# A change to a kernel

A Trainium2 kernel in raw Bass. Each change is traced through the code before it is run; then its result is given, and at the end why.

## The inputs

From the reference program:

~~~python
D_MODEL = 1024
BATCH = 1
SEQ = 1024
DEPTH = 1
SSM_D_INNER = D_MODEL
SSM_HEAD_DIM = 64
SSM_HEADS = SSM_D_INNER // SSM_HEAD_DIM
SSM_GROUPS = 4
SSM_STATE = 128
SSM_CONV = 4
SSM_CHUNK = 128
SSM_CONV_DIM = SSM_D_INNER + 2 * SSM_GROUPS * SSM_STATE
ATT_D = D_MODEL
ATT_HEAD_DIM = 64
ATT_HEADS = ATT_D // ATT_HEAD_DIM
ATT_BLOCK = 128
RMS_EPS = 1e-6
IN_SPLITS = (SSM_D_INNER, SSM_CONV_DIM, SSM_HEADS, ATT_D, ATT_D, ATT_D, ATT_HEADS, ATT_D, D_MODEL, D_MODEL)
IN_COLS = SSM_D_INNER + SSM_CONV_DIM + SSM_HEADS + 4 * ATT_D + ATT_HEADS + 2 * D_MODEL
CONV_CH = D_MODEL // 2
CONV_WIDTH = 31
DA_HEADS = 4
DA_HEAD_DIM = 64
DA_V_DIM = 2 * DA_HEAD_DIM
ATTN_W = DA_HEADS * DA_V_DIM
N_BRANCH = 2
COL_CONV = 2 * CONV_CH
COL_Q = DA_HEADS * 2 * DA_HEAD_DIM
COL_K = DA_HEADS * 2 * DA_HEAD_DIM
COL_V = ATTN_W
COL_GATE = N_BRANCH * D_MODEL
IN_COLS_2 = COL_CONV + COL_Q + COL_K + COL_V + COL_GATE
N_GROUPS = 4
EXPERTS_PER_GROUP = 8
TOP_K_IN_GROUP = 2
Q_BLOCK = 128
def setup_inputs(seed=0):
    out = dict(first_inputs(seed))
    for name, value in second_inputs(seed + 1).items():
        if name != "x":
            out[name + "_2"] = value
    return out
def setup_inputs(seed=0):
    import zlib
    import numpy as np
    out = dict(_drawn_inputs(seed))
    spreads = {}
    factors = {'conv_dw_b_2': 3.686,
     'conv_ln_b_2': 6.175,
     'q_norm_g_2': 3.197,
     'k_norm_g_2': 3.254,
     'lambda_q1_2': 3.608,
     'lambda_k1_2': 8.0,
     'b_router_group_2': 3.933,
     'b_router_expert_2': 7.66}
    for name, (base, spread) in spreads.items():
        noise = np.random.default_rng([zlib.crc32(name.encode()), seed]).standard_normal(out[name].shape)
        drawn = base * np.exp(spread * noise) if base else spread * noise
        out[name] = __import__('jax').numpy.asarray(drawn.astype(out[name].dtype))
    for name, factor in factors.items():
        out[name] = (out[name] * factor).astype(out[name].dtype)
    return out
~~~

## The kernel

This version passes the check below. Parts that the changes do not touch are left out, as marked.

~~~python
from contextlib import ExitStack
import concourse.bass as bass
from concourse import mybir
F32 = mybir.dt.float32
F32R = mybir.dt.float32r
BF16 = mybir.dt.bfloat16
I32 = mybir.dt.int32
U32 = mybir.dt.uint32
ACT = mybir.ActivationFunctionType
ALU = mybir.AluOpType
AX = mybir.AxisListType
P = 128
SEQ = 1024
D = 1024
TT = SEQ // P
KC = D // P
BANK = 512
EPS = 1e-6
HEADS, HD = 16, 64
GROUPS, STATE, CONV = 4, 128, 4
# ... lines 21 to 30 left out
DH, DHD = 4, 64
# ... lines 32 to 37 left out
NG, EPG = 4, 8
NE = NG * EPG
# ... lines 40 to 42 left out
NBLK = NE + EXTRA
EMPTY = 4096
NEG = -1e30
REGION = 8192
class Steps:
    def __init__(self, eng, sem, base=0):
        self.eng, self.sem, self.base, self.n = eng, sem, base, 0
# ... lines 50 to 58 left out
        self.nc, self.ctx = nc, ctx
# ... lines 60 to 66 left out
        self.before = sb("before", [P, P])
# ... lines 68 to 74 left out
        self.slot_row = ints[:, 256:256 + NBLK]
# ... lines 76 to 90 left out
    def at(self, region, offset, size):
        a = region * REGION + offset
        return self.arena[:, a:a + size]
# ... lines 94 to 99 left out
    def sem(self, ctx, name):
        s = ctx.enter_context(self.nc.semaphore(name))
        ctx.callback(lambda: self.nc.gpsimd.sem_clear(s))
        return s
# ... lines 104 to 109 left out
        block = ctx.enter_context(nc.Block())
        @block.vector
        def _(dve):
            nc.vector.memset(zero, 0.0)
        @block.gpsimd
        def _(pool):
            for m, v in ((c.ident, 0.0), (c.ones, 1.0), (c.upto, 1.0), (c.before, 1.0),
                         (c.identb, 0.0), (c.maskb, 0.0), (c.maskTb, 0.0)):
                pool.memset(m[:], v).then_inc(filled, 1)
            pool.wait_ge(filled, 7)
            one = [[-1, P]]
            up = [[1, P]]
            for m in (c.ident, c.identb):
                pool.affine_select(out=m[:], in_=m[:], compare_op=ALU.not_equal, fill=1.0, base=0,
                                   pattern=one, channel_multiplier=1).then_inc(shaped, 1)
            pool.affine_select(out=c.upto[:], in_=c.upto[:], compare_op=ALU.is_ge, fill=0.0, base=0,
                               pattern=up, channel_multiplier=-1).then_inc(shaped, 1)
            pool.affine_select(out=c.before[:], in_=c.before[:], compare_op=ALU.is_gt, fill=0.0,
                               base=0, pattern=up, channel_multiplier=-1).then_inc(shaped, 1)
            pool.affine_select(out=c.maskb[:], in_=c.maskb[:], compare_op=ALU.is_ge, fill=NEG,
                               base=0, pattern=one, channel_multiplier=1).then_inc(shaped, 1)
            pool.affine_select(out=c.maskTb[:], in_=c.maskTb[:], compare_op=ALU.is_ge, fill=NEG,
                               base=0, pattern=[[0, 4], [1, P]], channel_multiplier=-1)\
                .then_inc(shaped, 1)
            pool.wait_ge(shaped, 6)
def phase_norm_T(c, name, src, dst, xn, gain_dram, src_dram=None, background=None):
# ... lines 136 to 138 left out
    with ExitStack() as ctx:
        loaded = [c.sem(ctx, f"{name}_loaded{t}") for t in range(2)]
# ... lines 141 to 145 left out
        block = ctx.enter_context(nc.Block())
# ... lines 147 to 150 left out
        def _(sp):
            with nc.allow_non_contiguous_dma(reason="a gain vector by chunks"):
                sp.dma_start(gain, gain_dram.rearrange("(k p) -> p k", p=P))\
                    .then_inc(loaded[0], 16)
            if src_dram is not None:
                rows = src_dram.rearrange("(t p) d -> p t d", p=P)
                for t in range(2):
                    sp.dma_start(srcv[:, 4 * t:4 * t + 4, :], rows[:, 4 * t:4 * t + 4, :])\
                        .then_inc(loaded[t], 16)
            if background is not None:
                background(sp)
        @block.scalar
        def _(act):
            for g in range(NG2 + 1):
                for t in range(2 * g, 2 * g + 2) if g < NG2 else ():
                    if src_dram is not None and t % 4 == 0:
                        act.wait_ge(loaded[t // 4], 32 if t == 0 else 16)
                    nc.scalar.activation(xnv[:, t, :], srcv[:, t, :], ACT.Square,
                                         accum_out=ss[:, t:t + 1]).then_inc(squared, 1)
                if g:
                    act.wait_ge(meaned, g)
                    nc.scalar.activation(two(rstd, g - 1), two(rstd, g - 1), ACT.Sqrt)\
                        .then_inc(rooted, 1)
# ... lines 174 to 202 left out
        def _(pe):
            for n in range(2 * TT):
                t, h = divmod(n, 2)
                pe.wait_ge(ready, t + 1)
                if n >= 8:
                    pe.wait_ge(placed, n - 7)
                for k in range(4):
                    kk = 4 * h + k
                    mm = nc.tensor.transpose(c.ps[:, n % 8, k * P:(k + 1) * P],
                                             xnv[:, t, kk * P:(kk + 1) * P], c.ident[:])
                mm.then_inc(turned, 1)
# ... lines 214 to 225 left out
        W = TT * n2
# ... lines 227 to 231 left out
        self.loaded, self.logits = c.sem(ctx, "dec_loaded"), c.sem(ctx, "dec_logits")
# ... lines 233 to 255 left out
        V, dve, W = self.nc.vector, self.nc.vector, self.st.then_wait
# ... lines 257 to 300 left out
        V, W = self.nc.vector, self.st.then_wait
# ... lines 302 to 351 left out
        V, d = self.nc.vector, self.decays
# ... lines 353 to 359 left out
class ForgetSums:
# ... lines 361 to 363 left out
        self.parts = [r[0:HEADS, :] for r in c.rounded("dec_run", 1, 4 * SEQ, SEQ)]
        self.turned, self.step = c.sem(ctx, "fs_turned"), c.sem(ctx, "fs_step")
        self.stored = c.sem(ctx, "fs_stored")
# ... lines 367 to 378 left out
    def aside(self, n, tapped, by_act, by_vec, moved):
        V, W = self.nc.vector, self.st.then_wait
        high, low = self.parts
# ... lines 382 to 421 left out
        block = ctx.enter_context(nc.Block())
        @block.scalar
        def _(act):
            act.sem_inc(y_diag, 4)
            act.sem_inc(state, 1)
            act.sem_inc(y_off, 1)
            with act.Fori(0, TT) as i:
                act.wait_ge(state, i + 1)
                for dst, src in ((bTc.rearrange("p (g s) -> p g s", g=4), bcv[:, 0:4, bass.ds(i * P, P)]),
                                 (cTc.rearrange("p (g s) -> p g s", g=4), bcv[:, 4:8, bass.ds(i * P, P)]),
                                 (btok, tokv[:, bass.ds(i, 1), D:D + 512].rearrange("p a n -> p (a n)"))):
                    nc.scalar.activation(dst, src, ACT.Identity).then_inc(staged, 1)
                for g in range(GROUPS):
                    act.wait_ge(spread, i * 4 + (g + 5))
                    act.wait_ge(y_diag, i * 4 + (g + 3))
                    for r in range(HPG):
                        h = g * HPG + r
                        x = nc.scalar.activation(dec[g % 2][:, r * P:(r + 1) * P],
                                                 c.ps[:, 1 + g % 2, r * P:(r + 1) * P], ACT.Exp,
                                                 bias=d.ncs[:, bass.ds(i * HEADS + h, 1)])
                    x.then_inc(decayed, 1)
        @block.gpsimd
        def _(pool):
            pool.sem_inc(spread, 4)
            with pool.Fori(0, TT) as i:
                for g in range(GROUPS):
                    pool.wait_ge(spread, i * 4 + (g + 3))
                    nc.gpsimd.tensor_tensor(
                        decayed_in[g % 2].rearrange("p (r l) -> p r l", r=HPG),
                        c.upto[:].unsqueeze(1).to_broadcast([P, HPG, P]),
                        d.dta[:, bass.ds(i * HEADS + g * HPG, HPG)].unsqueeze(2)
                        .to_broadcast([P, HPG, P]), ALU.mult).then_inc(laid, 1)
                pool.wait_ge(summed, i + 1)
                nc.gpsimd.tensor_tensor(
                    hv(skipped), hv(tokv[:, bass.ds(i, 1), 0:D].rearrange("p a n -> p (a n)")),
                    d.skip.unsqueeze(2).to_broadcast([P, HEADS, HD]), ALU.mult).then_inc(skip, 1)
# ... lines 458 to 540 left out
def convolve_tap(dve, x, taps, bias, src, acc, tapped):
    n = taps.shape[2]
    b, back = divmod(x, n)
# ... lines 544 to 550 left out
def phase_dense(c, name, jobs, region, aside=None, trailing=0, move=(), made_by=None, gated_by=(),
# ... lines 552 to 554 left out
    raw = [c.at(region, u * 2 * BANK, 2 * BANK).rearrange("p (k n) -> p k n", k=2) for u in range(2)]
# ... lines 556 to 562 left out
    before = lambda n, act: TT * sum(1 for x in on_act[:n] if x == act)
    splits = [n for n, j in enumerate(jobs) if j[2] in ("split", "split_T")]
    with ExitStack() as ctx:
        kept = {n: c.sem(ctx, f"{name}_kept{n}") for n in splits}
# ... lines 567 to 576 left out
        block = ctx.enter_context(nc.Block())
# ... lines 578 to 583 left out
        def _(sp):
            for u in range(NS // 2):
                j, k = steps[2 * u]
                if u >= 2:
                    sp.wait_ge(w_low, 2 * (u - 1))
                sp.dma_start(raw[u % 2], jobs[j][1][:, k:k + 2, :]).then_inc(wload[u % 2], 16)
                if k == 4 and j - 1 in splits:
                    store(sp, j - 1)
                if fetch is not None and u in fetch:
                    fetch[u](sp)
            if at_end is not None:
                at_end(sp, kept)
            for m in splits[-1:]:
                store(sp, m)
            for m in splits:
                sp.wait_ge(kept[m], 32)
        @block.gpsimd
        def _(pool):
            if fill is not None:
                fill(pool, by_vec, kept)
# ... lines 604 to 727 left out
def phase_turn(c, name, src, dst, gate=None, groups=0, gain_dram=None, gain_times=1.0, width=D):
# ... lines 729 to 737 left out
    with ExitStack() as ctx:
        loaded, squared = c.sem(ctx, f"{name}_loaded"), c.sem(ctx, f"{name}_squared")
# ... lines 740 to 742 left out
        block = ctx.enter_context(nc.Block())
        halves = n_k // 4
        @block.sync
        def _(sp):
            if gain_dram is not None:
                with nc.allow_non_contiguous_dma(reason="a gain vector by chunks"):
                    g = gain_dram.rearrange("(k p) -> p k", p=P)
                    if g.shape[1] == 1 and n_k > 1:
                        for k in range(n_k):
                            sp.dma_start(gain[:, k:k + 1], g).then_inc(loaded, 16)
                    else:
                        sp.dma_start(gain, g).then_inc(loaded, 16)
        loads = 0 if gain_dram is None else (16 * n_k if gain_dram.shape[0] == P else 16)
        @block.scalar
        def _(act):
            if groups:
                for t in range(TT):
                    if gate is not None:
                        act.wait_ge(gated, t + 1)
                    for g in range(groups):
                        nc.scalar.activation(dst[:, t * width + g * gw:t * width + (g + 1) * gw],
                                             sv[:, t, g * gw:(g + 1) * gw], ACT.Square,
                                             accum_out=ss[:, t * ng + g:t * ng + g + 1])\
                            .then_inc(squared, 1)
                act.wait_ge(step, 1)
                nc.scalar.activation(rstd, rstd, ACT.Sqrt).then_inc(rooted, 1)
        @block.vector
        def _(dve):
# ... lines 771 to 784 left out
            if gain_dram is not None:
                dve.wait_ge(loaded, loads)
                if gain_times != 1.0:
                    V.tensor_scalar(gain, gain, gain_times, None, ALU.mult).then_inc(loaded, 16)
                    dve.wait_ge(loaded, loads + 16)
# ... lines 790 to 801 left out
        def _(pe):
            for n in range(halves * TT):
                t, h = divmod(n, halves)
                if groups:
                    pe.wait_ge(ready, t + 1)
                elif gate is not None:
                    pe.wait_ge(gated, t + 1)
                if n >= 8:
                    pe.wait_ge(placed, n - 7)
                for k in range(4):
                    mm = nc.tensor.transpose(c.ps[:, n % 8, k * P:(k + 1) * P],
                                             sv[:, t, (4 * h + k) * P:(4 * h + k + 1) * P],
                                             c.ident[:])
                mm.then_inc(turned, 1)
SPLIT = 48
class Heads:
# ... lines 818 to 830 left out
    def load_a(self, sp, att, h):
        rows = lambda n, a0, a1: att[n][h * HD + a0:h * HD + a1, :]
# ... lines 833 to 835 left out
        at = P - SPLIT
# ... lines 837 to 840 left out
    def load_b(self, sp, att, h):
        rows = lambda n, a0, a1: att[n][h * HD + a0:h * HD + a1, :]
# ... lines 843 to 849 left out
def phase_forget_attention(c, att, heads, sums_dram, inverse_dram, shift_dram):
# ... lines 851 to 860 left out
    VW = 3 * HD
    vh, vl = ([c.named(f"fa_v{n}{s}", 5, (2 * s + n) * TT * VW, TT * VW, F32R)
               .rearrange("p (t n) -> p t n", t=TT) for s in range(2)] for n in range(2))
    low = [c.named(f"fa_pl{s}", 5, 4 * TT * VW + s * BANK, BANK, F32R) for s in range(4)]
# ... lines 865 to 871 left out
    with ExitStack() as ctx:
# ... lines 873 to 883 left out
        block = ctx.enter_context(nc.Block())
        @block.sync
        def _(sp):
# ... lines 887 to 912 left out
            def keep_sums(h):
                sp.wait_ge(summed, 2 * h + 2)
                sp.dma_start(sums_dram[h:h + 1, :], c.small[row_of(h), 0:SEQ]).then_inc(sums_kept, 16)
# ... lines 916 to 918 left out
            def spread_inverse(h):
# ... lines 920 to 925 left out
                sp.dma_start(rinv[h // 2 % 2][rows_of(h), :],
                             inverse_dram[h:h + 1, :].to_broadcast([HD, SEQ])).then_inc(inverse_in, 16)
# ... lines 928 to 946 left out
        def _(pool):
            for s in range(2):
                nc.gpsimd.memset(f32(vh[s][:, :, HD:2 * HD]), 1.0).then_inc(filled, 1)
                nc.gpsimd.memset(f32(vl[s][:, :, HD:2 * HD]), 0.0).then_inc(filled, 1)
            for h in range(HEADS):
                for i, (g, j) in enumerate(TILES):
                    x = NT * h + i
                    w = BANK - max(0, j - 4 * g) * P
                    pool.wait_ge(rounded, x + 1)
                    if x >= 4:
                        pool.wait_ge(valued, x - 3)
                    nc.gpsimd.tensor_tensor(low[x % 4][:, 0:w], prob[x % 3][:, 0:w],
                                            f32(high[x % 4][:, 0:w]), ALU.subtract).then_inc(lowered, 1)
# ... lines 960 to 1087 left out
        def _(dve):
# ... lines 1089 to 1110 left out
            def norm(p):
                dve.wait_ge(inverse_in, 32 * (p + 1))
                ys = out[:, p * SEQ:(p + 1) * SEQ]
                V.tensor_tensor(ys, ys, rinv[p % 2], ALU.mult).then_inc(normed, 1)
# ... lines 1115 to 1137 left out
def phase_out_norm(c, merged, w_high, w_low, x_dram, post_dram, x1, x1_dram, gain_dram, dst, tmp):
    nc = c.nc
    mv = merged.rearrange("p (k s) -> p k s", k=KC)
    xv = x1.rearrange("p (t d) -> p t d", t=TT)
    dv = dst.rearrange("p (k s) -> p k s", k=KC)
    part = [c.rounded(f"on_m{s}", tmp, 2 * s * D, D) for s in range(2)]
    xn = [c.at(tmp, 4 * D + s * D, D) for s in range(2)]
# ... lines 1145 to 1151 left out
    with ExitStack() as ctx:
        S = lambda n: c.sem(ctx, "on_" + n)
        loaded, params = S("loaded"), S("params")
        m_high, m_low, product = S("m_high"), S("m_low"), S("product")
        squared, meaned, rooted, inverted = S("squared"), S("meaned"), S("rooted"), S("inverted")
        scaled, added = S("scaled"), S("added")
        squared2, meaned2, rooted2, inverted2 = S("squared2"), S("meaned2"), S("rooted2"), S("inverted2")
        ready, turned, placed = S("ready"), S("turned"), S("placed")
        kept = S("kept")
        block = ctx.enter_context(nc.Block())
        @block.sync
        def _(sp):
            rows = x_dram.rearrange("(t p) d -> p t d", p=P)
            to = x1_dram.rearrange("(t p) d -> p t d", p=P)
            sp.dma_start(post, bcast(post_dram, D)).then_inc(params, 16)
            with nc.allow_non_contiguous_dma(reason="a gain vector by chunks"):
                sp.dma_start(gain, gain_dram.rearrange("(k p) -> p k", p=P)).then_inc(params, 16)
            for t in range(2):
                sp.dma_start(xv[:, 4 * t:4 * t + 4, :], rows[:, 4 * t:4 * t + 4, :]).then_inc(loaded, 16)
            for t in range(TT):
                sp.wait_ge(added, t + 1)
                sp.dma_start(to[:, t, :], xv[:, t, :]).then_inc(kept, 16)
            sp.wait_ge(kept, 16 * TT)
# ... lines 1175 to 1208 left out
        def _(act):
# ... lines 1210 to 1214 left out
            def first_square(t):
                act.wait_ge(product, t + 1)
                if t:
                    act.wait_ge(added, t)
# ... lines 1219 to 1222 left out
            def second_square(t):
                act.wait_ge(added, t + 1)
# ... lines 1225 to 1244 left out
        def _(dve):
            V = nc.vector
            def low(t):
# ... lines 1248 to 1250 left out
            def residual(t):
# ... lines 1252 to 1262 left out
                if t % 4 == 0:
                    dve.wait_ge(loaded, 32)
                V.tensor_tensor(xv[:, t, :], xv[:, t, :], scaled_, ALU.add).then_inc(added, 1)
# ... lines 1266 to 1295 left out
        block = ctx.enter_context(nc.Block())
        @block.sync
        def _(sp):
            sp.dma_start(raw_taps[0:CW, 0:CCH], dw_w).then_inc(params, 16)
            with nc.allow_non_contiguous_dma(reason="a bias vector by chunks"):
                sp.dma_start(c.tap_bias2, dw_b.rearrange("(b p) -> p b", p=P)).then_inc(params, 16)
            sp.wait_ge(params, 32)
        @block.tensor
        def _(pe):
            pe.wait_ge(params, 32)
            for b in range(NB):
                mm = nc.tensor.transpose(c.ps[:, 7, b * CW:(b + 1) * CW],
                                         raw_taps[0:CW, b * P:(b + 1) * P], c.ident[0:CW, 0:CW])
            mm.then_inc(turned, 1)
        @block.vector
        def _(dve):
            dve.wait_ge(turned, 1)
            nc.vector.tensor_copy(c.taps2.rearrange("p b j -> p (b j)"), c.ps[:, 7, 0:NB * CW])
# ... lines 1314 to 1340 left out
        V = self.nc.vector
# ... lines 1342 to 1363 left out
class Lambdas:
# ... lines 1365 to 1367 left out
        self.rows = c.small[:, 200:200 + 4 * DHD].rearrange("p (j n) -> p j n", j=4)
        self.prod = c.small[:, 456:456 + 2 * DHD].rearrange("p (j n) -> p j n", j=2)
        self.params = c.sem(ctx, "da_params")
    def load(self, sp, q_g, k_g, lambdas):
        with self.nc.allow_non_contiguous_dma(reason="two gain vectors"):
# ... lines 1373 to 1376 left out
            for j, l in enumerate(lambdas):
                sp.dma_start(self.rows[:, j, :], bcast(l, DHD)).then_inc(self.params, 16)
def phase_diff_attention(c, q_tok, k_tok, lam, v, o, q_region, k_region):
# ... lines 1380 to 1383 left out
    parts = [c.named(n, r, 0, DH * SEQ, F32R, 2) for n, r in (("da_k", k_region), ("da_q", q_region))]
# ... lines 1385 to 1402 left out
    with ExitStack() as ctx:
        S = lambda n: c.sem(ctx, "da_" + n)
        lam_step, lam_dots, lam_exped = S("lam_step"), S("lam_dots"), S("lam_exped")
        laid, high, low = S("laid"), S("high"), S("low")
# ... lines 1407 to 1409 left out
        summed, stored = S("summed"), S("stored")
        block = ctx.enter_context(nc.Block())
        @block.tensor
        def _(pe):
            def lay(x):
                t, j = divmod(x, 2)
                if x >= 8:
                    pe.wait_ge(low, x - 7)
# ... lines 1418 to 1452 left out
            def values(n):
                h, t = UNITS[n]
                if n >= 2:
                    pe.wait_ge(stored, n - 1)
# ... lines 1457 to 1465 left out
            pe.wait_ge(low, NP)
# ... lines 1467 to 1510 left out
        def _(dve):
# ... lines 1512 to 1518 left out
            for x in range(NP):
# ... lines 1520 to 1522 left out
                V.scalar_tensor_tensor(out=by_head(parts[j][1])[:, :, at],
                                       in0=c.ps[:, x % 8, :].rearrange("p (h s) -> p h s", h=DH),
                                       scalar=gain[:, 1 - j:2 - j], in1=f32(by_head(parts[j][0])[:, :, at]),
                                       op0=ALU.mult, op1=ALU.subtract).then_inc(low, 1)
# ... lines 1527 to 1538 left out
            def combine(n):
# ... lines 1540 to 1542 left out
                if n >= 4:
                    dve.wait_ge(stored, n - 3)
# ... lines 1545 to 1553 left out
            def store(n):
                h, t = UNITS[n]
                dve.wait_ge(summed, n + 1)
                V.tensor_scalar(ov[:, t, h * DV:(h + 1) * DV], c.ps[:, 2 + n % 2, 0:DV],
                                rinv[n % 4][:, 0:1], None, ALU.mult).then_inc(stored, 1)
# ... lines 1559 to 1568 left out
class TurnedHeads:
# ... lines 1570 to 1577 left out
        self.loaded, self.squared, self.summed, self.meaned = (
            S("loaded"), S("squared"), S("summed"), S("meaned"))
        self.rooted, self.inverted, self.scaled = S("rooted"), S("inverted"), S("scaled")
        self.gained, self.turned, self.placed = S("gained"), S("turned"), S("placed")
    def load(self, sp, gain):
        with self.nc.allow_non_contiguous_dma(reason="a gain vector"):
            sp.dma_start(self.gain, gain.rearrange("(p a) -> p a", a=1)).then_inc(self.loaded, 16)
# ... lines 1585 to 1594 left out
    def on_vector(self, n):
        V = self.nc.vector
# ... lines 1597 to 1603 left out
        elif n == 4:
            V.wait_ge(self.summed, TT)
            V.tensor_scalar(rstd, rstd, 1.0 / DV, EPS, ALU.mult, ALU.add).then_inc(self.meaned, 1)
            V.wait_ge(self.loaded, 16)
# ... lines 1608 to 1634 left out
class ChannelNorm:
    NB = CCH // P
    def __init__(self, c, ctx, acc, mean, rstd, sq, at):
        self.c, self.nc, self.at = c, c.nc, at
# ... lines 1639 to 1642 left out
        self.params, self.convolved, self.meaned, self.kept = (
            S("params"), S("convolved"), S("meaned"), S("kept"))
# ... lines 1645 to 1658 left out
    def mean_on_tensor(self, pe, by_act, by_vec):
# ... lines 1660 to 1662 left out
        pe.wait_ge(self.kept, 1)
# ... lines 1664 to 1668 left out
    def on_scalar(self, n):
        act = self.nc.scalar
        n -= self.at
        if n == 1:
            act.wait_ge(self.meaned, 1)
            act.activation(self.mean, self.c.ps[:, 0:2, :].rearrange("p b n -> p (b n)"),
                           ACT.Identity, scale=-1.0 / CCH).then_inc(self.kept, 1)
# ... lines 1676 to 1688 left out
    def on_vector(self, n):
        V = self.nc.vector
        n -= self.at
        if n in (1, 2):
            V.wait_ge(self.kept, 1)
# ... lines 1694 to 1708 left out
def phase_out_route(c, merged, w_high, w_low, x1_dram, x2, gain_dram, xn_dram, keep_dram, w_group,
# ... lines 1710 to 1713 left out
    xv = x2.rearrange("p (t d) -> p t d", t=TT)
    mv = merged.rearrange("p (k s) -> p k s", k=KC)
    part = [c.rounded(f"or_m{s}", region, 4 * D + 2 * s * D, D) for s in range(2)]
    xn = [c.at(region, s * D, D) for s in range(2)]
# ... lines 1718 to 1725 left out
    def take(n, parts=P):
# ... lines 1727 to 1755 left out
    wrapped = take(NBLK)
# ... lines 1757 to 1761 left out
    with ExitStack() as ctx:
# ... lines 1763 to 1765 left out
        added, kept, stored = S("added"), S("kept"), [S("stored0"), S("stored1")]
# ... lines 1767 to 1772 left out
        block = ctx.enter_context(nc.Block())
        @block.vector
        def _(dve):
# ... lines 1776 to 1779 left out
            ts = lambda o, a, x, y, op0, op1: W(V.tensor_scalar(o, a, x, y, op0, op1))
            def low(t):
# ... lines 1782 to 1784 left out
            def residual(t):
# ... lines 1786 to 1788 left out
                V.tensor_tensor(xv[:, t, :], flat(2 * (t % 2)), xv[:, t, :], ALU.add)\
                    .then_inc(added, 1)
# ... lines 1791 to 1865 left out
            W(V.scalar_tensor_tensor(out=below, in0=blocks, scalar=float(P), in1=no_block, op0=ALU.mult,
                                     op1=ALU.add))
            W(V.tensor_tensor_scan(upto, ones_e, blocks, 0.0, ALU.mult, ALU.add))
            W(V.scalar_tensor_tensor(out=k2, in0=upto, scalar=float(P), in1=below, op0=ALU.mult,
                                     op1=ALU.subtract))
            W(V.scalar_tensor_tensor(out=one, in0=ranks, scalar=float(P), in1=bt(k2), op0=ALU.is_ge,
# ... lines 1872 to 1875 left out
            W(V.scalar_tensor_tensor(out=t3(dest_f, 2), in0=eidx[:, :, 0:2].rearrange("p t j -> p j t"),
                                     scalar=float(P), in1=t3(dest_f, 2), op0=ALU.mult, op1=ALU.add))
            W(V.tensor_copy(c.dest, dest_f))
            ts(c.place_no, c.dest, P - 1, None, ALU.bitwise_and, ALU.bypass)
            ts(c.block_no, c.dest, 7, None, ALU.arith_shift_right, ALU.bypass)
# ... lines 1881 to 1884 left out
            ts(s2, e2, 1.0, None, ALU.add, ALU.bypass)
# ... lines 1886 to 1897 left out
            tt(cmp_, bl(bno, NE), bt(upto, EXTRA), ALU.is_ge)
            W(V.tensor_reduce(bex, cmp_, AX.X, ALU.add))
            ts(bex, bex, float(NE - 1), None, ALU.min, ALU.bypass)
            W(V.tensor_copy(c.extra_expert, bex))
            W(V.tensor_copy(c.extra_count, upto[:, NE - 1:NE]))
            dve.wait_ge(listed, 1)
            rows = c.ps[:, 1, 0:NBLK]
            ts(wrapped, rows, float(SEQ - EMPTY), float(-SEQ), ALU.is_ge, ALU.mult)
            V.scalar_tensor_tensor(out=c.slot_token, in0=wrapped, scalar=float(EMPTY), in1=rows,
                                   op0=ALU.add, op1=ALU.add).then_inc(slots, 1)
            ts(c.slot_row, rows, float(EMPTY), None, ALU.add, ALU.bypass)
            W(V.tensor_copy(c.slot_weight, c.ps[:, 1, NBLK:2 * NBLK]))
        @block.sync
        def _(sp):
            of = x1_dram.rearrange("(t p) d -> p t d", p=P)
            keep = keep_dram.rearrange("(t p) d -> p t d", p=P)
            rows = xn_dram.rearrange("(t p) d -> p t d", p=P)
            sp.dma_start(xv[:, 0:4, :], of[:, 0:4, :]).then_inc(x_in[0], 16)
            sp.dma_start(row_gain, bcast(gain_dram, D)).then_inc(params, 16)
            with nc.allow_non_contiguous_dma(reason="narrow router weights, once"):
                sp.dma_start(w[:, :, 0:NG], cols(w_group)).then_inc(params, 16)
                sp.dma_start(w[:, :, NG:NL], cols(w_expert)).then_inc(params, 16)
                sp.dma_start(bias[:, 0:NG], bcast(b_group, NG)).then_inc(params, 16)
                sp.dma_start(bias[:, NG:NL], bcast(b_expert, NE)).then_inc(params, 16)
            sp.dma_start(xv[:, 4:8, :], of[:, 4:8, :]).then_inc(x_in[1], 16)
            for t in range(TT):
                sp.wait_ge(added, t + 1)
                sp.dma_start(keep[:, t, :], xv[:, t, :]).then_inc(kept, 16)
                sp.wait_ge(ready, t + 1)
                sp.dma_start(rows[:, t, :], xn[t % 2]).then_inc(stored[t % 2], 16)
            sp.wait_ge(product, TT)
            prefetch(sp)
            sp.wait_ge(kept, 16 * TT)
        @block.gpsimd
        def _(pool):
            pool.iota(c.expert_no, pattern=[[1, NE]], base=0, channel_multiplier=0)\
# ... lines 1934 to 1938 left out
            pool.wait_ge(kept, 16 * TT)
# ... lines 1940 to 1943 left out
            for s in range(2):
                pool.wait_ge(stored[s], 16 * TT // 2)
            pool.wait_ge(slots, 1)
            for s in range(2):
                pool.indirect_dma_start(
                    out=x_first[s], out_offset=None, in_=xn_dram,
                    in_offset=bass.IndirectOffsetOnAxis(c.slot_token[:, s:s + 1], 0),
                    bounds_check=SEQ - 1, oob_is_err=False).then_inc(gathered[s], 16)
        @block.scalar
        def _(act):
# ... lines 1954 to 1958 left out
            def square(t):
                act.wait_ge(added, t + 1)
                if t >= 2:
                    act.wait_ge(turned, 2 * t - 2)
                    act.wait_ge(stored[t % 2], 16 * (t // 2))
# ... lines 1964 to 1987 left out
        def _(pe):
            def multiply(t, n):
                pe.wait_ge(m_low, t + 1)
                if t >= 2:
                    pe.wait_ge(added, t - 1)
# ... lines 1993 to 2032 left out
            nc.tensor.matmul(c.ps[:, 0, 0:TT * NE], c.before[:], both.rearrange("p t n -> p (t n)"),
                             start=True, stop=False, skip_group_check=True)
            nc.tensor.matmul(c.ps[:, 0, 0:TT * NE], c.ones[:],
# ... lines 2036 to 2045 left out
def expert_raw(c, extra):
    W = KC * DE
    if extra:
        return [c.named("xe_raw", 5, W, W)] * 3
    return [c.named(f"ex_raw{m}", *((3, 0), (3, W), (5, W))[m], W) for m in range(3)]
def load_half(sp, raw, experts, e, loaded, m, h):
    kc = (KC, KC, DE // P)[m]
    to = raw[m].rearrange("p (k n) -> p k n", k=kc)
    of = experts[m][bass.ds(e, 1)].rearrange("a (k p) n -> p (a k) n", p=P)
    ks = slice(h * kc // 2, (h + 1) * kc // 2)
    sp.dma_start(to[:, ks, :], of[:, ks, :]).then_inc(loaded[m][h], 16)
def load_expert(sp, raw, experts, e, loaded):
    for m in range(3):
        for h in range(2):
            load_half(sp, raw, experts, e, loaded, m, h)
def phase_experts(c, name, x_dram, y_dram, experts, raw, extra, loaded=None, at_end=None,
                  gathered=None):
    nc = c.nc
    ns = 1 if extra else 2
    steps = EXTRA if extra else NE // 2
    first = NE if extra else 0
    FC = DE // P
    W = KC * DE
    GATE, UP, DOWN = range(3)
    part = [[p.rearrange("p (k n) -> p k n", k=(KC, KC, FC)[m])
             for p in c.rounded(f"{name}_w{m}", m, 0, W)] for m in range(3)]
    at = 4 * REGION
# ... lines 2073 to 2082 left out
    assert at <= 5 * REGION + W
# ... lines 2084 to 2087 left out
    with ExitStack() as ctx:
        S = lambda n: c.sem(ctx, f"{name}_{n}")
        if loaded is None:
            loaded = [[S(f"loaded{m}{h}") for h in range(2)] for m in range(3)]
        high = [S(f"high{m}") for m in range(3)]
        low = [S(f"low{m}") for m in range(3)]
        used = [S(f"used{m}") for m in range(3)]
        if gathered is None:
            gathered = [S("gathered0"), S("gathered1")]
# ... lines 2097 to 2105 left out
        stored, freed = [S("stored0"), S("stored1")], S("freed")
        block = ctx.enter_context(nc.Block())
# ... lines 2108 to 2126 left out
        def _(sp):
            if extra:
                def cycle(now, before, after):
                    if after:
                        i = after[0]
                        no = sp.value_load(c.extra_expert[0:1, bass.ds(i, 1)], min_val=0,
                                           max_val=NE - 1)
                        for m in range(3):
                            for h in range(2):
                                sp.wait_ge(low[(m - 1) % 3], i * 2 + (4 if m else 2))
                                load_half(sp, raw, experts, no, loaded, m, h)
                run(sp, cycle)
                return
            def load(i, s, which):
                b = i * ns + s
                for m in which:
                    for h in range(2):
                        sp.wait_ge(low[m], b * 2 + (h + 1))
                        load_half(sp, raw, experts, b, loaded, m, h)
            def cycle(now, before, after):
                if after and after is not FIRST:
                    load(*after, (GATE, UP))
                if now and now is not FIRST:
                    load(*now, (DOWN,))
            run(sp, cycle)
            sp.wait_ge(low[GATE], 2 * NE + 2)
            sp.wait_ge(low[UP], 2 * NE + 2)
            at_end(sp)
        @block.gpsimd
        def _(pool):
            def gather(i, s):
                b = i * ns + s
                pool.wait_ge(x_turned, b + 1)
                nc.gpsimd.tensor_copy(c.gather_at[s], c.slot_token[:, bass.ds(b + first, 1)])\
                    .then_inc(indexed, 1)
                pool.wait_ge(indexed, b + 1)
                pool.sem_inc(asked, 1)
                pool.indirect_dma_start(
                    out=x[s], out_offset=None, in_=x_dram,
                    in_offset=bass.IndirectOffsetOnAxis(c.gather_at[s], 0),
                    bounds_check=SEQ - 1, oob_is_err=False).then_inc(gathered[s], 16)
            def scatter(at):
                i, s = at
                b = i * ns + s
                if not extra and at is not FIRST:
                    pool.wait_ge(stored[1 - s], i * 16 + (16 if s else 0))
                    pool.sem_inc(freed, 1)
                pool.wait_ge(half0, b + 2)
                pool.wait_ge(half1, b + 2)
                nc.gpsimd.tensor_copy(c.scatter_at[s], c.slot_row[:, bass.ds(b + first, 1)])\
                    .then_inc(placed_at, 1)
                pool.wait_ge(placed_at, b + 1)
                pool.sem_inc(asked, 1)
# ... lines 2180 to 2186 stand in the diff
                if now and not extra and now[0] is not end:
                    gather(now[0] + 1, now[1])
                if before:
                    scatter(before)
                    if extra:
                        pool.wait_ge(stored[0], before[0] * 16 + 16)
                        pool.sem_inc(freed, 1)
            if extra:
# ... lines 2195 to 2200 left out
            if not extra:
                for s in range(ns):
                    pool.wait_ge(stored[s], 16 * steps)
        @block.tensor
        def _(pe):
# ... lines 2206 to 2210 left out
            def turn_x(i, s):
                b = i * ns + s
                pe.wait_ge(gathered[s], i * 16 + 16)
# ... lines 2214 to 2218 left out
            def product(i, s, m, bank_free):
# ... lines 2220 to 2222 left out
                for k in range(KC):
                    if k % (KC // 2) == 0:
                        pe.wait_ge(low[m], b * 2 + (3 + k // (KC // 2)))
# ... lines 2226 to 2236 left out
            def down(i, s):
                b = i * ns + s
                pe.wait_ge(low[DOWN], b * 2 + 4)
# ... lines 2240 to 2263 left out
        def _(act):
            def hi(m):
                def f(i, s):
                    b = i * ns + s
                    act.wait_ge(used[m], b + 1)
                    for h in range(2):
                        act.wait_ge(loaded[m][h], b * 16 + 16)
# ... lines 2271 to 2274 left out
            def hi_x(i, s):
                b = i * ns + s
                act.wait_ge(x_turned, b + (ns + 1))
                act.wait_ge(used[UP], b + 1)
                nc.scalar.activation(xT[s][0], flat(0, 2), ACT.Identity).then_inc(x_high, 1)
            def silu(i, s):
                act.wait_ge(used[GATE], i * ns + s + 2)
                nc.scalar.activation(hid[s], c.ps[:, 2 + GATE, :], ACT.Silu).then_inc(opened, 1)
# ... lines 2283 to 2308 left out
        def _(dve):
            V = nc.vector
            def lo(m):
                def f(i, s):
                    b = i * ns + s
                    for h in range(2):
                        dve.wait_ge(high[m], b * 2 + (h + 1))
                        V.tensor_tensor(half_of(part[m][1], h), raw[m][:, h * W // 2:
                                                                       (h + 1) * W // 2],
                                        half_of(as_f32(part[m][0]), h), ALU.subtract)\
                            .then_inc(low[m], 1)
# ... lines 2320 to 2325 left out
            def hide(i, s):
                b = i * ns + s
                dve.wait_ge(opened, b + 2)
                dve.wait_ge(used[UP], b + 2)
                V.tensor_tensor(hid[s], hid[s], c.ps[:, 2 + UP, :], ALU.mult).then_inc(hidden, 1)
# ... lines 2331 to 2341 left out
            def cycle(now, before, after):
                if before:
                    lo_h(*before)
                if after:
                    lo(GATE)(*after)
                if now:
                    hide(*now)
                if after:
                    lo_x(*after)
                    lo(UP)(*after)
# ... lines 2352 to 2354 left out
                    lo(DOWN)(*now)
            for m in range(3):
                dve.sem_inc(low[m], 2)
            dve.sem_inc(x_low, 1)
            dve.sem_inc(hidden, 1)
            dve.sem_inc(h_low, 1)
            dve.sem_inc(half1, 1)
            run(dve, cycle)
def phase_combine(c, x2, y_dram, out_dram, tmp, back):
    nc = c.nc
    xv = x2.rearrange("p (t d) -> p t d", t=TT)
    rows = out_dram.rearrange("(t p) d -> p t d", p=P)
    buf = tmp.rearrange("p (t j d) -> p t j d", t=TT, j=2)
    parts = y_dram.rearrange("(j t p) d -> p t j d", p=P, j=2)
    with ExitStack() as ctx:
        got = [c.sem(ctx, f"cb_got{t}") for t in range(TT)]
        added, stored = c.sem(ctx, "cb_added"), c.sem(ctx, "cb_stored")
        block = ctx.enter_context(nc.Block())
        @block.vector
        def _(dve):
            for t in range(TT):
                dve.wait_ge(got[t], 16)
                dve.wait_ge(back[t], 16)
                for j in range(2):
                    if j:
                        dve.wait_ge(added, 2 * t + 1)
                    nc.vector.tensor_tensor(xv[:, t, :], xv[:, t, :], buf[:, t, j, :], ALU.add)\
                        .then_inc(added, 1)
        @block.sync
        def _(sp):
            for t in range(TT):
                sp.dma_start(buf[:, t], parts[:, t]).then_inc(got[t], 16)
            for t in range(TT):
                sp.wait_ge(added, 2 * t + 2)
                sp.dma_start(rows[:, t, :], xv[:, t, :]).then_inc(stored, 16)
            sp.wait_ge(stored, 16 * TT)
def _build(nc, a, out, upto=99):
    with ExitStack() as ctx:
        c = Chip(nc, ctx)
        R = lambda r: c.at(r, 0, REGION)
        ys = nc.dram_tensor("expert_out", (2 * SEQ, D), F32).ap()
        zeroed = c.sem(ctx, "zeroed")
        zero = c.at(4, REGION - D, D)
        phase_constants(c, zero)
        def background(sp):
            with nc.allow_non_contiguous_dma(reason="per-channel vectors by chunks"):
                for j in range(CONV):
                    sp.dma_start(c.taps[:, :, j], a["conv_w"][0][j].rearrange("(b p) -> p b", p=P))\
                        .then_inc(zeroed, 16)
# ... lines 2404 to 2407 left out
        decays = Decays(c, ctx, R(0), c.at(4, REGION // 2, REGION // 2))
        phase_norm_T(c, "pre", R(1), R(0), R(2), a["pre_norm_g"][0], src_dram=a["x"][0],
# ... lines 2410 to 2415 left out
        xbc_in, xbc_out = c.at(1, 0, 2 * REGION), c.at(3, 0, 2 * REGION)
# ... lines 2417 to 2419 left out
        def convolve_xbc(n, tapped, by_act, by_vec, moved):
            for x in range(FIRST_TAP[n], FIRST_TAP[n + 1]):
                b, back = divmod(x, CONV)
                if back == 0:
# ... lines 2424 to 2442 left out
        att = {n: nc.dram_tensor(f"att_{n}", (D, SEQ), F32).ap() for n in ("qh", "ql", "kh", "kl")}
        for n in ("vh", "vl"):
            att[n] = nc.dram_tensor(f"att_{n}", (SEQ, D), F32).ap()
        att["f"] = nc.dram_tensor("att_f", (HEADS, 2, SEQ), F32).ap()
# ... lines 2447 to 2454 left out
        phase_dense(c, "z", [(T(R(0)), wcol(w_in, C_Z, n), "act", half(R(4), n), ACT.Silu)
                             for n in range(2)], 5, begin=forget, aside=forget.aside,
                    at_end=lambda sp, kept: forget.store(sp, att))
# ... lines 2458 to 2466 left out
        def fill_heads(pool, by_vec, kept):
            pool.wait_ge(by_vec, 2 * TT)
            heads.fill_a(pool)
            pool.wait_ge(kept[7], 32)
            heads.fill_b(pool)
        def first_heads(sp, kept):
            for j in (3, 4, 5, 6):
                sp.wait_ge(kept[j], 32)
            for h in range(2):
                heads.load_a(sp, att, h)
            sp.wait_ge(kept[7], 32)
# ... lines 2478 to 2494 left out
        def gate_heads(n, tapped, by_act, by_vec, moved):
            for x in range(2 * (n - 2 * KC), 2 * (n - 2 * KC) + 2):
                if 0 <= x < KC:
# ... lines 2498 to 2500 left out
                    nc.vector.tensor_tensor(yk, yk, T(R(1))[:, x, :], ALU.mult).then_inc(tapped, 1)
# ... lines 2502 to 2526 left out
        x1_dram = nc.dram_tensor("x1_kept", (SEQ, D), F32).ap()
# ... lines 2528 to 2580 left out
        out2_high, out2_low = ([c.named(f"w2_{n}{k}", r, k * D, D, F32R) for k in range(KC)]
# ... lines 2582 to 2597 left out
        def beside_gb2(n, tapped, by_act):
# ... lines 2599 to 2601 left out
            if not odd and 0 <= k < KC:
# ... lines 2603 to 2607 left out
                nc.scalar.activation(out2_high[k], out2_raw[k], ACT.Identity).then_inc(w2_high, 1)
        def aside_gb2(n, tapped, by_act, by_vec, moved):
# ... lines 2610 to 2616 left out
            if odd and 0 <= k < KC:
                nc.vector.wait_ge(w2_high, k + 1)
                nc.vector.tensor_tensor(out2_low[k], out2_raw[k], out2_high[k].bitcast(F32),
# ... lines 2620 to 2627 left out
                    fetch={0: load_gains, 2 * KC + 1: lambda sp: fetch_out2(sp, range(KC // 2)),
                           2 * KC + KC // 2: fetch_late},
                    middle={KC: heads2.on_tensor, MEAN: channels.mean_on_tensor,
                            VARIANCE: channels.variance_on_tensor},
                    ready={6: channels.done, 7: channels.done})
        if upto < 9:
            return c
        xn = nc.dram_tensor("expert_in", (SEQ, D), F32).ap()
        x2_dram = nc.dram_tensor("x2_kept", (SEQ, D), F32).ap()
        experts = [a["w_gate_e_2"][0], a["w_up_e_2"][0], a["w_down_e_2"][0]]
        raw = expert_raw(c, False)
        loaded = [[c.sem(ctx, f"ex_loaded{m}{h}") for h in range(2)] for m in range(3)]
        back = [c.sem(ctx, f"cb_back{t}") for t in range(TT)]
        gathered = [c.sem(ctx, f"ex_gathered{s}") for s in range(2)]
        phase_out_route(c, R(1), out2_high, out2_low, x1_dram, R(4), a["ffn_norm_g_2"][0], xn, x2_dram,
                        a["w_router_group_2"][0], a["w_router_expert_2"][0],
                        a["b_router_group_2"][0], a["b_router_expert_2"][0], R(2), 5,
                        [c.at(4, s * D, D) for s in range(2)], gathered,
                        prefetch=lambda sp: load_expert(sp, raw, experts, 0, loaded))
        if upto < 10:
            return c
        def bring_back(sp):
            kept = x2_dram.rearrange("(t p) d -> p t d", p=P)
            xv = R(3).rearrange("p (t d) -> p t d", t=TT)
            for t in range(TT):
                sp.dma_start(xv[:, t, :], kept[:, t, :]).then_inc(back[t], 16)
        phase_experts(c, "ex", xn, ys, experts, raw, False, loaded, at_end=bring_back,
                      gathered=gathered)
        phase_experts(c, "xe", xn, ys, experts, expert_raw(c, True), True)
        phase_combine(c, R(3), ys, out[0], c.at(0, 0, 2 * REGION), back)
        return c
_INS = ['x', 'pre_norm_g', 'w_in', 'conv_w', 'conv_b', 'dt_bias', 'a_log', 'd_skip', 'ssm_norm_g',
        'fgate_b', 'w_branch_ssm', 'w_branch_att', 'w_out', 'post_norm_g', 'attn_norm_g_2',
        'w_in_2', 'conv_dw_w_2', 'conv_dw_b_2', 'conv_ln_g_2', 'conv_ln_b_2', 'w_conv_out_2',
        'q_norm_g_2', 'k_norm_g_2', 'lambda_q1_2', 'lambda_k1_2', 'lambda_q2_2', 'lambda_k2_2',
        'subln_g_2', 'w_attn_out_2', 'w_out_2', 'ffn_norm_g_2', 'w_router_group_2',
        'b_router_group_2', 'w_router_expert_2', 'b_router_expert_2', 'w_gate_e_2', 'w_up_e_2',
        'w_down_e_2']
def kernel(**inputs):
# ... lines 2667 to 2672 left out
    for name in _INS:
        v = _np.ascontiguousarray(inputs[name])
        arrays[f"in_{name}"] = v
        args[name] = nc.dram_tensor(f"in_{name}", v.shape, _mybir.dt.from_np(v.dtype),
                                    kind="ExternalInput").ap()
    out = nc.dram_tensor("out_0", (1, SEQ, D), _mybir.dt.float32, kind="ExternalOutput").ap()
# ... lines 2679 to 2681 left out
~~~

## The check

Each version is built for the chip and then run in the instruction-level simulator with its race detector on. The run must end, and the outputs must be finite and agree with the reference within bounds. A version can fail by a data race, a semaphore race, a deadlock, NaN or inf, wrong values, a read of memory that it has not written, or a refusal by the build. The simulator fills memory that was never written with NaN and refuses most reads of bytes that still belong to an earlier tile.

## Change 1, to the kernel above

~~~diff
--- before.py
+++ after.py
@@ -2180,7 +2180,7 @@
                 pool.indirect_dma_start(
                     out=y_dram, out_offset=bass.IndirectOffsetOnAxis(c.scatter_at[s], 0),
                     in_=y[s], in_offset=None,
-                    bounds_check=2 * SEQ - 1, oob_is_err=False).then_inc(stored[s], 16)
+                    bounds_check=2 * SEQ - 1, oob_is_err=False, compute_op=ALU.add).then_inc(stored[s], 16)
             def cycle(now, before, after):
                 if extra and after:
                     gather(*after)
~~~

### Trace

1. There is one hunk, in `scatter` of `phase_experts`. The indirect DMA from `y[s]` to `y_dram` gains `compute_op=ALU.add`, so it reads its destination rows and adds instead of replacing them. It touches DRAM `expert_out` (`ys`, 2048 x 1024, fp32) and the source `y[s]`, and it signals `stored[s]` by 16 as before. Index tile, bounds, shapes and increments do not change. Both instances, "ex" and "xe", run this line.

2. Is the operation legal on this queue? It is issued as `pool.indirect_dma_start`. The Trainium skill's DMA page ties per-element accumulation to SWDGE, that is to GpSimd, which is the issuing engine here. `ys` is F32, and `y[s]` passed as a plain copy source. No PSUM and no transpose is involved. Legality closes on the issuing engine.

3. Can one row be named twice in one DMA? The DMA page warns that a repeated index keeps only one addend. `c.slot_row` is `rows + EMPTY`, with EMPTY = 4096. `rows` comes from `c.ps[:, 1, 0:NBLK]`, the listing matmul. A slot with nothing listed has rows = 0, so its row is 4096, above `bounds_check=2 * SEQ - 1` = 2047, and is dropped by `oob_is_err=False`. A filled slot gives a row in 0..2047. The destination is expert times P plus rank, `eidx * P + dest_f`, with overflow moved to the extra blocks, so each (choice, token) pair holds one slot. `phase_combine` reads `"(j t p) d -> p t j d"`, all 2048 rows. That is 1024 tokens times two choices, one row each. No row receives two addends, in one DMA or over all blocks.

4. Can two accumulates be in flight together? In "ex", ns = 2. For (0, 1) the wait is `stored[0] >= 0*16 + 16`, the completion of (0, 0). For (1, 0) it is `stored[1] >= 16`, the completion of (0, 1). For (7, 1) it is `stored[0] >= 128`, eight scatters of slot 0. For the last, (15, 1), it is `stored[0] >= 256`. Only FIRST skips the wait, and it has no predecessor. Each wait stands on Pool before the next `indirect_dma_start`, and the count is a full multiple of 16 on a semaphore for that slot. The read half of every accumulate therefore follows the previous write's landing.

5. Does "xe" keep this? Its `scatter` skips the wait on the other slot, but `cycle` follows each one with `pool.wait_ge(stored[0], before[0] * 16 + 16)`. Trip 0 waits for 16 and trip 3 would wait for 64. At the end of "ex", `pool.wait_ge(stored[s], 16 * steps)` waits for 256 on both slots before the block closes. No two accumulates overlap across the two phases.

6. What does the first add read? A plain scatter never needed old contents, whereas this one needs zero in every row. Unwritten DRAM would be NaN, and NaN plus a value stays NaN. `_build` makes `ys` first, then the semaphore `zeroed`, then `zero = c.at(4, REGION - D, D)`, a [128, 1024] tile that `nc.vector.memset(zero, 0.0)` fills in `phase_constants`. A tile of that size is one 128-row slab of `ys`, and 16 such slabs make 2048 rows. `background(sp)` issues DMAs counted on `zeroed`. The printed ones load `c.taps`, and lines 2404 to 2407 of that function are left out. The stores of `zero` into `ys` are thus not printed. The printed parts supply the zero source, its width D, the semaphore name and the early declaration of `ys`, and show no other use for them. This supports a full clear, but does not prove it.

7. Would such a clear be ordered before the first scatter? `background` runs on SP inside the "pre" norm phase, many blocks earlier. `Decays` receives the upper half of region 4, which overlaps `zero`, so any reads from that tile would have to finish before its bytes are written again. Any such wait would be in the omitted part. No printed line writes `ys` between there and `phase_experts`.

8. Do values or waits downstream shift? 0 + x returns x in fp32, apart from the sign of a zero. `y[s]` is only read, and its release still follows `stored` through `freed`. The increment remains 16, so no wait changes its count.

9. Weighing: duplicates, overlap and engine legality close. The riskiest access is the new read of `ys` by the first accumulate into each row. It rests on the clear suggested by `zero` and `zeroed`; if that clear were absent, NaN would be met first. The forecast is a pass, with that one reservation.

Verdict before the run: it passes the check (chance of passing: 80 in 100).

### Result

The version produced NaN or inf.

~~~text
NonfiniteError: expert_out has 262144 nan elements, 100%
~~~

## Trying a fix

The message names `expert_out`, which is `ys`, with 262144 NaN elements, 100% of what was checked. That number fits the first load of `phase_combine`: `parts[:, t]` is 128 x 2 x 1024, and one scatter moves only 131072. Uncleared DRAM is NaN, `compute_op=ALU.add` makes each scatter add `y[s]` to it, and NaN plus a value stays NaN; the plain scatter replaced it. Step 6 saw this need, but took `zero` and `zeroed` as support for a clear. The result speaks against one; what left-out lines do with them stays unknown. A repair that keeps the accumulate into `ys` must write zeros to all 2048 rows and finish before the first scatter. Directly after `phase_constants`, `zero` is still intact; later, `Decays` is handed the part of region 4 that holds it.

~~~diff
--- before.py
+++ after.py
@@ -2397,4 +2397,12 @@
         zero = c.at(4, REGION - D, D)
         phase_constants(c, zero)
+        with ExitStack() as clearing:
+            cleared = c.sem(clearing, "ys_cleared")
+            block = clearing.enter_context(nc.Block())
+            @block.sync
+            def _(sp):
+                for r in range(2 * TT):
+                    sp.dma_start(ys[r * P:(r + 1) * P, :], zero).then_inc(cleared, 16)
+                sp.wait_ge(cleared, 16 * 2 * TT)
         def background(sp):
             with nc.allow_non_contiguous_dma(reason="per-channel vectors by chunks"):
~~~

Sixteen stores of 128 rows cover all 2048 rows of `ys`, and SP waits for 16 * 16 = 256 before the block closes, so every accumulate starts from zero. The scatters keep their order through `stored`, and each row receives one addend. The semaphore is scoped, so later phases get it back. New risks are the extra block's boundary and a hidden fault in how the accumulate treats rows out of bounds; both look small. Chance of passing: 86 in 100.

The patched version passed the check.

The run confirms that zeros in all 2048 rows before the first scatter remove the fault, and that the extra block and its semaphore pass the check; the patched version was not run on a chip. It does not test which read raised the message. The patch cures the fault and keeps every accumulating scatter. The 16 stores end before the "pre" norm phase starts.

## Why change 1 failed

The DMA page of the Trainium skill states that an accumulate reads its destination and writes it later. It follows that every row needs a defined value before its first add, and here that value must be zero. The plain scatter protected these lines, since it replaced each row and needed no initial value.

A chip would be harmed too (not run): the code would add to whatever `expert_out` held before, and be right only if that were zero.

The trace in hindsight. Step 6 went wrong. It derived the cause of the failure, "Unwritten DRAM would be NaN", and then set it aside, as a reservation only, by supposing a clear from the names `zero` and `zeroed`. It said the printed parts "show no other use for them", yet the printed `background` uses `zeroed` to count the loads of `c.taps`, by `.then_inc(zeroed, 16)`. The name is no evidence of a store into `ys`. No printed line initialises `ys`, and the original scatter gave no reason for one: by step 3 each of the 2048 rows received one replacing write. That should have made NaN the forecast.

The patched version bears this out: it adds only a clear of `ys`, and it passes. Step 7 examined the ordering of a clear for which no printed line speaks, and the "0 + x" of step 8 and the pass of step 9 rested on it. The waits in steps 4 and 5 recount correctly.

To carry over. When a DMA scatter changes from replacing to accumulating, find the line that writes every destination row before the first add. A buffer or semaphore whose name suggests a clear is not such a line.
